# A change to a kernel

A Trainium2 kernel in Tile for eight cores. Each change is traced through the code before it is run; then its result is given, and at the end why.

## The inputs

From the reference program:

~~~python
D_MODEL = 1024
BATCH = 1
SEQ = 2048
DEPTH = 1
N_MIXERS = 2
N_LRU = (DEPTH + N_MIXERS - 1) // N_MIXERS
N_SSD = DEPTH // N_MIXERS
CONV_W = 4
EPS = 1e-6
LRU_WIDTH = D_MODEL
LRU_HEADS = 8
LRU_BLOCK = LRU_WIDTH // LRU_HEADS
LRU_C = 8.0
SSD_D_INNER = 2 * D_MODEL
SSD_HEAD_DIM = 64
SSD_HEADS = SSD_D_INNER // SSD_HEAD_DIM
SSD_GROUPS = 4
SSD_HPG = SSD_HEADS // SSD_GROUPS
SSD_STATE = 128
SSD_CHUNK = 128
SSD_CONV_DIM = SSD_D_INNER + 2 * SSD_GROUPS * SSD_STATE
SSD_IN_DIM = SSD_D_INNER + SSD_CONV_DIM + SSD_HEADS
N_EXPERTS = 16
N_EXPERT_GROUPS = 4
EXPERTS_PER_GROUP = N_EXPERTS // N_EXPERT_GROUPS
TOP_K = 2
D_EXPERT = D_MODEL // 4
kernel_name = "hybrid_rglru_ssd_grouped_moe_adaln"
~~~

The reference program's inputs, by name, type and shape, before any split over the cores:

~~~text
x: bfloat16 [1, 2048, 1024]
c: bfloat16 [1, 1024]
ada_w: bfloat16 [1, 1024, 6144]
ada_b: bfloat16 [1, 6144]
norm1_g: bfloat16 [1, 1024]
norm2_g: bfloat16 [1, 1024]
lru_w_in: bfloat16 [1, 1024, 2048]
lru_conv_w: bfloat16 [1, 4, 1024]
lru_conv_b: bfloat16 [1, 1024]
lru_wa: bfloat16 [1, 8, 128, 128]
lru_ba: bfloat16 [1, 1024]
lru_wx: bfloat16 [1, 8, 128, 128]
lru_bx: bfloat16 [1, 1024]
lru_lambda: bfloat16 [1, 1024]
lru_w_out: bfloat16 [1, 1024, 1024]
ssd_w_in: bfloat16 [0, 1024, 5152]
ssd_conv_w: bfloat16 [0, 4, 3072]
ssd_conv_b: bfloat16 [0, 3072]
ssd_dt_bias: bfloat16 [0, 32]
ssd_a_log: bfloat16 [0, 32]
ssd_d: bfloat16 [0, 32]
ssd_norm_g: bfloat16 [0, 2048]
ssd_w_out: bfloat16 [0, 2048, 1024]
router_w: bfloat16 [1024, 16]
router_b: bfloat16 [16]
moe_w_gate: bfloat16 [1, 16, 1024, 256]
moe_w_up: bfloat16 [1, 16, 1024, 256]
moe_w_down: bfloat16 [1, 16, 256, 1024]
final_norm_g: bfloat16 [1024]
~~~

## The kernel

This version passes the check below. Parts that the changes do not touch are left out, as marked.

~~~python
import math
import concourse.bass as bass
from concourse.libnrt import PhysicalAddress, get_dma_mask_from_physical, logical_to_physical_core_id
from concourse import mybir
BF = mybir.dt.bfloat16
F32 = mybir.dt.float32
I32 = mybir.dt.int32
AF = mybir.ActivationFunctionType
OP = mybir.AluOpType
AX = mybir.AxisListType
EIGHT = ("core_a", "core_b", "hbm")
GROUPS = [list(range(8))]
EPS = 1e-6
TILES = (6, 14)
BATCHES = (2, 2, 1, 1, 1, 1, 1, 1)
# ... lines 16 to 25 left out
def kernel(tc, ins, outs):
# ... lines 27 to 31 left out
    V, S, G, T = nc.vector, nc.scalar, nc.gpsimd, nc.tensor
    ET = mybir.EngineType
    with (
        tc.sbuf_pool(name="const", bufs=1) as cp,
        tc.sbuf_pool(name="wts", bufs=1) as wp,
        tc.sbuf_pool(name="big", bufs=1) as bp,
        tc.sbuf_pool(name="small", bufs=2) as sp,
        tc.tile_pool(name="dr", bufs=1, space=bass.MemoryType.DRAM) as dp,
        tc.psum_pool(name="ps", bufs=4) as pp,
        tc.psum_pool(name="pa", bufs=2) as ap_,
        tc.psum_pool(name="pt", bufs=2) as tp,
        tc.manual_schedule(engines={ET.PE, ET.Activation, ET.DVE, ET.Pool, ET.SP}),
    ):
        def bank(name):
            return pp.tile([128, 512], F32, name=name, tag="bank")
        def abank(name):
            return ap_.tile([128, 512], F32, name=name, tag="acc")
# ... lines 49 to 55 left out
        mx_pool = tc.sbuf_pool(name="mx", bufs=1)
# ... lines 57 to 79 left out
        G.memset(identf[:], 1.0)
        G.affine_select(out=identf[:], in_=identf[:], compare_op=OP.is_equal, fill=0.0, base=0, pattern=[[-1, 128]], channel_multiplier=1)
# ... lines 82 to 97 left out
        for n, nm in ((0, "lru_conv_w"), (4, "lru_conv_b"), (5, "lru_ba"), (6, "lru_bx"), (7, "lru_lambda")):
            src = ins[nm][0] if n == 0 else ins[nm][:, :]
            (G if n in (4, 5, 6) else nc.sync).dma_start(out=rowsB[n : n + src.shape[0], :], in_=src)
# ... lines 101 to 113 left out
        def rstd_from(ss, name):
            ms = sp.tile([128, 1], F32, name=f"ms_{name}", tag="ms")
            V.tensor_scalar(ms[:], ss, 1.0 / 1024, EPS, OP.mult, OP.add)
            r = sp.tile([128, 1], F32, name=f"r_{name}", tag="rstd")
            G.tensor_tensor(r[:], ms[:], mhalf[:], OP.pow)
# ... lines 119 to 127 left out
        def send_in(cc, sems, o, i, **kw):
            r = sems.pop(0)
# ... lines 130 to 139 left out
        def mod_cols(w, brow, name):
            mps = bank(f"modp{name}")
# ... lines 142 to 148 left out
        def normed(h):
            junk = sp.tile([128, 1024], BF, name="junk", tag="junk", bufs=1)
            ss = sp.tile([128, 1], F32, name="ss", tag="ss")
            S.activation(junk[:], xt[h][:], AF.Square, accum_out=ss[:])
            r = rstd_from(ss[:], f"n1{h}")
            xn = sp.tile([128, 1024], BF, name="xn", tag="xn")
# ... lines 155 to 157 left out
        with tc.collective(replica_groups=GROUPS, shared_outs=[hA[0][:], hA[1][:], modA[:]], sems=5, stream="a") as cc:
            sems = list(cc.sems)
            def gather_x(h, xn, between=None):
# ... lines 161 to 164 left out
                for q in range(2):
                    V.tensor_copy(own[:, q], pt[:, :, q * 64 : q * 64 + 64])
                    send_in(cc, sems, hA[h][:, q].rearrange("p (r f) -> p r f", r=8), own[:, q].rearrange("p k t -> p (k t)"), repeat="R p f -> S p R f")
                    if between is not None and q == 0:
# ... lines 169 to 171 left out
            def flip_x(h):
                pt = pp.tile([128, 8, 128], BF, name=f"xT{h}", tag="bank")
# ... lines 174 to 180 left out
            def send_mod():
                mA = mod_cols(adaA, adabA, "A")
                send_in(cc, sems, modA[:], mA[:], repeat="R p f -> S p R f")
# ... lines 184 to 187 left out
            for _ in range(2):
                wp_ = bank("wp_")
                T.matmul(wp_[:], lhsT=win[:, 0, 1, :], rhs=win[:, 0:4, 1, :], start=True, stop=True)
            gather_x(1, xn1)
        mid = tc.collective(replica_groups=GROUPS, shared_outs=[g12[:], modB[:], Vall[:], yr[0][:], yr[1][:], x1d[:, :], meta[:]], sems=11, stream="r")
        rcc = mid.__enter__()
        rsems = list(rcc.sems)
        iota = cp.tile([128, 128], I32, name="iota")
        G.iota(iota[:], pattern=[[1, 128]], base=0, channel_multiplier=0)
        pidx = cp.tile([128, 1], I32, name="pidx")
        G.iota(pidx[:], pattern=[[1, 1]], base=0, channel_multiplier=1)
        qi = cp.tile([128, 16], I32, name="qi")
        G.iota(qi[:], pattern=[[1024, 2], [64, 8]], base=0, channel_multiplier=0)
        thi = cp.tile([128, 8, 4, 17], I32, name="thi")
        G.iota(thi[:], pattern=[[0, 8], [0, 4], [128, 17]], base=0, channel_multiplier=0)
        trif = cp.tile([128, 128], F32, name="trif")
        G.memset(trif[:], 1.0)
        G.affine_select(out=trif[:], in_=trif[:], compare_op=OP.is_ge, fill=0.0, base=0, pattern=[[1, 128]], channel_multiplier=-1)
        ltg = cp.tile([128, 4, 4], F32, name="ltg")
        G.memset(ltg[:], 1.0)
        G.affine_select(out=ltg[:], in_=ltg[:], compare_op=OP.is_gt, fill=0.0, base=0, pattern=[[1, 4], [-1, 4]], channel_multiplier=0)
        condr = mp.tile([128, 8, 128], BF, name="condr")
        G.tensor_copy(condr[:], cond[:, :, None].to_broadcast([128, 8, 128]))
        thr = cp.tile([128, 8, 4, 17], F32, name="thr")
        G.tensor_copy(thr[:], thi[:])
        G.affine_select(out=thr[:, 0:4], in_=thr[:, 0:4], compare_op=OP.is_gt, fill=1e9, base=0, pattern=[[1, 4], [-1, 4], [0, 17]], channel_multiplier=0)
        G.affine_select(out=thr[:, 4:8], in_=thr[:, 4:8], compare_op=OP.is_equal, fill=1e9, base=0, pattern=[[1, 4], [-1, 4], [0, 17]], channel_multiplier=0)
# ... lines 215 to 217 left out
        for _ in range(3):
            wp_ = bank("wp_")
# ... lines 220 to 230 left out
        def scaled_in(t):
            for k in range(8):
                V.tensor_scalar(wins[:, k, t], win[:, k, t], a1[:, k : k + 1], None, OP.mult)
            bps = bank("bps")
# ... lines 235 to 262 left out
        def inproj(s, t):
            if t:
                p = tp.tile([128, 512], F32, name="px", tag="tbank")
            else:
                p = pgs[s] = bank("pg")
# ... lines 268 to 274 left out
        def gelu(s):
            gel[s] = mp.tile([128, 512], BF, name="gel", bufs=4)
            S.activation(gel[s][:], pgs[s][:], AF.Gelu_apprx_tanh, bias=binc[:, 0:1])
        def conv(s):
            c0 = s * 512
            pc = bank("pc")
# ... lines 281 to 283 left out
        def biased(s):
            pc = pcs[s]
            xbs[s] = mp.tile([128, 512], BF, name="xb", bufs=2)
            V.tensor_scalar(xbs[s][:], pc[:], cols[:, 20:21], None, OP.add)
        def gates(s):
            pr, pi = abank("pr"), abank("pi")
            T.matmul(pr[:], lhsT=wax[:, 0, :], rhs=xbs[s][:], start=True, stop=True)
            T.matmul(pi[:], lhsT=wax[:, 1, :], rhs=xbs[s][:], start=True, stop=True)
            prs[s] = (pr, pi)
        def tanhs(s):
            pr, pi = prs[s]
            trs[s] = mp.tile([128, 512], F32, name="tr", bufs=2)
            ti = mp.tile([128, 512], BF, name="ti", bufs=2)
            S.activation(trs[s][:], pr[:], AF.Tanh, scale=0.5, bias=hba[:, 0:1])
            S.activation(ti[:], pi[:], AF.Tanh, scale=0.5, bias=hba[:, 1:2])
            tis[s] = ti
        def gated(s):
            ti = tis[s]
            ixs[s] = mp.tile([128, 512], BF, name="ix", bufs=2)
            V.scalar_tensor_tensor(ixs[s][:], ti[:], 1.0, xbs[s][:], OP.add, OP.mult)
        def decay(s):
            avs[s] = mp.tile([128, 512], F32, name="av", bufs=2)
            S.activation(avs[s][:], trs[s][:], AF.Exp, scale=c1[:], bias=c1b[:])
        def squared(s):
            ws[s] = mp.tile([128, 512], F32, name="w", bufs=2)
            V.scalar_tensor_tensor(ws[s][:], avs[s][:], 1.0 - 2.0**-23, avs[s][:], OP.min, OP.mult)
        def sqrt(s):
            S.activation(ws[s][:], ws[s][:], AF.Ln, scale=-1.0, bias=1.0)
            sqs[s] = mp.tile([128, 512], BF, name="sq", bufs=2)
            S.activation(sqs[s][:], ws[s][:], AF.Exp, scale=0.5, bias=lnh[:])
        hss = {}
        def bv(s):
            b = mp.tile([128, 512], BF, name="bv", bufs=2)
            V.tensor_tensor(b[:], ixs[s][:], sqs[s][:], OP.mult)
            return b
        def scan(s, b):
            hss[s] = mp.tile([128, 512], BF, name="hs", bufs=2)
# ... lines 321 to 328 left out
        def table(name):
            S.preload_act_table_set(name)
        LNEXP, GELU, SILU = "natural_log_exp_and_others", "gelu_apprx_tanh_and_others", "silu_and_others"
        table(GELU)
# ... lines 333 to 354 left out
        first = xbr[0:1, 3:4]
        gate(adaG[0:1, 0, 0:1], first)
        nc.sync.dma_start(out=adaG[:], in_=adaw[:, :, bass.ds(goff, 256)])
        gate(adaB[0:1, 0, 0:1], first)
        nc.sync.dma_start(out=adaB[:], in_=adaw[:, :, bass.ds(pid * 256 + 3072, 256)])
        gate(wown[0:1, 0:1], first)
        nc.sync.dma_start(out=wown[:], in_=ins["lru_w_out"][0, bass.ds(pid * 128, 128), :])
        load_out(0, first)
        load_out(1, first)
# ... lines 364 to 377 left out
        table(LNEXP)
# ... lines 379 to 387 left out
        tki_ = cp.tile([128, 2], I32, name="tki_")
# ... lines 389 to 396 left out
        p31i = cp.tile([128, 1], I32, name="p31i")
# ... lines 398 to 414 left out
        gps = bank("gps")
# ... lines 416 to 430 left out
        table(GELU)
# ... lines 432 to 439 left out
        wt = pp.tile([128, 8, 128], BF, name="wt", tag="bank")
# ... lines 441 to 469 left out
        g1p = bank("g1p")
# ... lines 471 to 481 left out
        table(LNEXP)
        vps = bank("vps")
# ... lines 484 to 488 left out
        lbp = bank("lbp")
# ... lines 490 to 492 left out
        xp = bank("xp")
# ... lines 494 to 506 left out
        for g, k in ((1, 0), (1, 1), (2, 0)):
            fold_g2(g, k, G)
# ... lines 509 to 511 left out
        def residual(h, n):
            if n == 0:
                x1bs[h] = bp.tile([128, 1024], BF, name=f"x1b{h}")
                ss2s[h] = sp.tile([128, 2], F32, name="ss2")
                lps[h] = abank("lp")
            x1b, lp = x1bs[h], lps[h]
            po = bank("po")
            for k in range(8):
                T.matmul(po[:], lhsT=yr[h][:, k, :], rhs=wout[:, k, n * 512 : n * 512 + 512], start=(k == 0), stop=(k == 7))
# ... lines 521 to 523 left out
            pos_[h, n] = po
        def add_residual(h, n):
            x1b, po = x1bs[h], pos_[h, n]
            c = slice(n * 512, n * 512 + 512)
            t1 = sp.tile([128, 512], F32, name="t1")
            V.tensor_tensor(t1[:], po[:], g12[:, 0, c], OP.mult)
            V.tensor_tensor(x1b[:, c], t1[:], xt[h][:, c], OP.add)
        def squares(h, n):
            c = slice(n * 512, n * 512 + 512)
            junk = sp.tile([128, 1024], BF, name="junk", tag="junk", bufs=1)
# ... lines 534 to 537 left out
        def route(h, fill=()):
            fill = list(fill)
            lp, ss2 = lps[h], ss2s[h]
            ss = sp.tile([128, 1], F32, name="ss", tag="ss")
            V.tensor_reduce(ss[:], ss2[:], AX.X, OP.add)
            r = sp.tile([128, 1], F32, name=f"r_n2{h}", tag="rstd")
            S.activation(r[:], ss[:], AF.Ln, scale=1.0 / 1024, bias=epst[:])
            S.activation(r[:], r[:], AF.Exp, scale=-0.5)
            lg = sp.tile([128, 16], F32, name="lg")
# ... lines 547 to 552 left out
            nm = sp.tile([128, 1], F32, name="nm")
            V.tensor_reduce(nm[:], lg[:], AX.X, OP.max, negate=True)
            e = sp.tile([128, 4, 4], F32, name="e")
# ... lines 556 to 560 left out
            gt = sp.tile(shp, F32, name="gt4")
            ge = sp.tile(shp, F32, name="ge4")
# ... lines 563 to 565 left out
            mt = mts[h] = sp.tile([128, 10], BF, name="mt")
# ... lines 567 to 573 left out
            rk = sp.tile([128, 4, 4], F32, name="rk4")
            V.tensor_reduce(rk[:], gt[:], AX.X, OP.add)
            yield
            top = sp.tile([128, 4, 4], F32, name="top")
            V.scalar_tensor_tensor(top[:], rk[:], 1.5, e[:], OP.is_lt, OP.mult)
            yield
            gs = sp.tile([128, 4], F32, name="gs")
            V.tensor_reduce(gs[:], top[:], AX.X, OP.add)
            yield
            gm = sp.tile([128, 1], F32, name="gm")
            V.tensor_reduce(gm[:], gs[:], AX.X, OP.max)
            yield
            eq = sp.tile([128, 4], F32, name="eq")
# ... lines 587 to 589 left out
            cum = sp.tile([128, 4], F32, name="cum")
            V.tensor_tensor_scan(cum[:], ones[:, 0:4], eq[:], 0.0, OP.mult, OP.add)
            yield
            ohf = sp.tile([128, 4], F32, name="ohf")
# ... lines 594 to 598 left out
            g4 = sp.tile([128, 4], F32, name="g4")
# ... lines 600 to 604 left out
        def run(*gens):
            todo = [[g, 0] for g in gens]
            while todo:
                for it in list(todo):
# ... lines 609 to 634 left out
        bv2 = bv(2)
        scan(2, bv2)
        add_residual(0, 1)
        squares(0, 1)
        load_up(3, 0, x1bs[0][0:1, 512:513])
        out_gate(2)
        bv3 = bv(3)
        def second_half():
            scan(3, bv3)
            yield
            out_gate(3)
            exchange(1)
            send_rows(0, 0)
            yield
        run(second_half(), route(0, ((2, 1),)))
        send_rows(0, 1)
        load_up(3, 1, mts[0][0:1, 0:1])
        fold_g2(3, 0)
        fold_g2(3, 1)
        for _ in range(9):
            wp_ = bank("wp_")
            T.matmul(wp_[:], lhsT=ident[:], rhs=hss[2][:], start=True, stop=True)
        for n in range(2):
            residual(1, n)
        add_residual(1, 0)
        squares(1, 0)
        for n, t in fgs.items():
            gate(t[0:1, 0:1], x1bs[1][0:1, 0:1])
            gate(t[32 * n : 32 * n + 1, 0:1], x1bs[1][32 * n : 32 * n + 1, 0:1])
            for m in range(2):
                nc.sync.dma_start(out=t[32 * n * m : 32 * n * m + 32 * n, :], in_=ins["final_norm_g"][m * 512 : m * 512 + 512].rearrange("(o n) -> o n", o=1).to_broadcast([32 * n, 512]))
        def rest_of_second():
            yield 3
            add_residual(1, 1)
            squares(1, 1)
            yield 5
            yield from route(1)
        mx_pool.__exit__(None, None, None)
        with tc.sbuf_pool(name="moe", bufs=1) as kp:
            rA = bp.tile([128, 8, 1024], BF, name="rA", tag="H0")
            rB = kp.tile([128, 2, 1024], BF, name="rB")
            recv = [rA[:, j] for j in range(8)] + [rB[:, j] for j in range(2)]
            ogA = bp.tile([128, 8, 1024], BF, name="ogA", tag="H1")
            ogB = wp.tile([128, 8, 1024], BF, name="ogB", tag="W")
            ogC = kp.tile([128, 4, 1024], BF, name="ogC")
            ogs = [ogA[:, 0:4], ogA[:, 4:8], ogB[:, 0:2], ogB[:, 2:4], ogB[:, 4:6], ogB[:, 6:8], ogC[:, 0:2], ogC[:, 2:4]]
# ... lines 681 to 686 stand in the diff
                m = meta[:, 0:Q]
                oh = (m[:, :, 0:4] if ps == 0 else left[:]).rearrange("p q g -> p g q")
                cps = bank("cps")
                W = 4 * Q
                tot = cps[:, 0:W].rearrange("p (g q) -> p g q", g=4)
                cmt = cps[:, W : 2 * W].rearrange("p (g q) -> p g q", g=4)
                yield "cps"
                T.matmul(tot, lhsT=ones[:], rhs=oh, start=True, stop=True)
                T.matmul(cmt, lhsT=trim[:], rhs=oh, start=True, stop=True)
                inc = kp.tile([128, 4, Q], F32, name=f"inc{ps}")
                V.tensor_tensor_scan(inc[:].rearrange("p g q -> p (g q)"), (rst1, rst0)[ps][:].rearrange("p g q -> p (g q)"), cps[:, 0:W], 0.0, OP.mult, OP.add)
                yield
                R, I0, I1 = ((8, 1, 9), (4, 0, 16))[ps]
                cmp = kp.tile([128, R, 4, I1 - I0], F32, name=f"cmp{ps}")
                V.tensor_tensor(cmp[:], inc[:, None, :, Q - 1 : Q].to_broadcast([128, R, 4, I1 - I0]), thr[:, 0:R, :, I0:I1], (OP.is_ge, OP.is_gt)[ps])
                yield
                base = kp.tile([128, R], F32, name=f"base{ps}")
                V.tensor_reduce(base[:], cmp[:].rearrange("p r g i -> p r (g i)"), AX.X, OP.add)
                yield
                rank_ = kp.tile([128, 4, Q], F32, name=f"rank{ps}")
                V.tensor_tensor(rank_[:], cmt, inc[:], OP.add)
                yield
                pm = kp.tile([128, 4, Q], F32, name=f"pm{ps}")
                V.scalar_tensor_tensor(pm[:], base[:, 0:4, None].to_broadcast([128, 4, Q]), 128.0, rank_[:], OP.mult, OP.add)
                yield
                if ps == 0:
                    lim = kp.tile([128, 4], F32, name="lim")
                    lim2 = kp.tile([128, 4], F32, name="lim2")
                    V.tensor_scalar(lim[:], base[:, 0:4], -128.0, 128.0 * NT, OP.mult, OP.add)
                    yield
                    V.scalar_tensor_tensor(lim2[:], base[:, 4:8], 128.0, lim[:], OP.mult, OP.min)
                    ok = kp.tile([128, 4, Q], F32, name="ok")
                    V.tensor_tensor(ok[:], rank_[:], lim2[:, :, None].to_broadcast([128, 4, Q]), OP.is_le)
                    yield
                    V.tensor_tensor(ok[:], ok[:], oh, OP.mult)
                    yield
                    V.tensor_tensor(pm[:], pm[:], ok[:], OP.mult)
                    yield
                else:
                    V.tensor_tensor(pm[:], pm[:], oh, OP.mult)
                    yield
                pos = kp.tile([128, Q], F32, name=f"pos{ps}")
                V.tensor_reduce(pos[:], pm[:].rearrange("p g q -> p q g"), AX.X, OP.add)
                yield
                posi = kp.tile([128, Q], I32, name=f"posi{ps}")
                V.tensor_scalar(posi[:], pos[:], -1.0, None, OP.add)
                yield
                hl = kp.tile([128, 2, Q], I32, name=f"hl{ps}")
# ... lines 735 to 738 left out
                hlb = kp.tile([128, 2, Q], BF, name=f"hlb{ps}")
                V.tensor_copy(hlb[:], hl[:])
                yield
                ahot = kp.tile([128, Q, NT], BF, name=f"ahot{ps}")
                V.tensor_tensor(ahot[:], iotab[:, None, 0:NT].to_broadcast([128, Q, NT]), hlb[:, 0, :, None].to_broadcast([128, Q, NT]), OP.is_equal)
                yield
                val = kp.tile([128, Q, 6], BF, name=f"val{ps}")
                G.tensor_copy(val[:, :, 0:1], m[:, :, bass.ds(4 + eid, 1)])
                G.tensor_copy(val[:, :, 1], tkf[:, 0:1].to_broadcast([128, Q]))
                G.tensor_copy(val[:, :, 2], tokB[:, 0:Q])
                G.tensor_copy(val[:, :, 3:5], m[:, :, 8:10])
                G.memset(val[:, :, 5:6], -4096.0)
                rr = kp.tile([128, Q, NT, 6], BF, name=f"rr{ps}")
                G.tensor_tensor(rr[:], ahot[:, :, :, None].to_broadcast([128, Q, NT, 6]), val[:, :, None, :].to_broadcast([128, Q, NT, 6]), OP.mult)
                bhot = kp.tile([128, Q, 128], BF, name=f"bhot{ps}")
                for q in range(0, Q, 8):
                    V.tensor_tensor(bhot[:, q : q + 8], iotab[:, None, :].to_broadcast([128, 8, 128]), hlb[:, 1, q : q + 8, None].to_broadcast([128, 8, 128]), OP.is_equal)
                    yield
                yield "srt"
                srt = bank("srt")
                for q in range(Q):
                    T.matmul(srt[:, 0 : NT * 6], lhsT=bhot[:, q, :], rhs=rr[:, q].rearrange("p t v -> p (t v)"), start=(q == 0), stop=(q == Q - 1))
                sv = kp.tile([128, NT, 6], F32, name=f"sv{ps}")
                V.tensor_copy(sv[:].rearrange("p t v -> p (t v)"), srt[:, 0 : NT * 6])
                yield
                me = kp.tile([128, NJ, 6], F32, name=f"me{ps}")
                V.tensor_copy(me[:], sv[:].rearrange("p (j h) v -> p h j v", h=2)[:, bass.ds(half, 1), :, :].rearrange("p o j v -> p (o j) v"))
                yield
                tki = kp.tile([128, NJ], I32, name=f"tki{ps}")
                V.tensor_tensor(tki[:], me[:, :, 1], me[:, :, 2], OP.add)
                d = ds[ps] = dict(me=me, tki=tki, sv=sv, x1=x1d[0:1024, :] if ps == 0 else x1d[:, :])
                yield "tki"
                rs = kp.tile([128, NJ], F32, name=f"rs{ps}")
                V.tensor_tensor(rs[:], me[:, :, 3], me[:, :, 4], OP.add)
                yield
                mine = iotab[0:1, 0:NT].rearrange("p (j h) -> p h j", h=2)[:, bass.ds(half, 1), :].rearrange("p o j -> p j o")
                cmg = kp.tile([1, NJ, 3], F32, name=f"cmg{ps}")
                V.tensor_tensor(cmg[:], mine.to_broadcast([1, NJ, 3]), base[0:1, None, 1:4].to_broadcast([1, NJ, 3]), OP.is_ge)
                yield
                nsf = kp.tile([1, NJ], F32, name=f"nsf{ps}")
                V.tensor_reduce(nsf[:], cmg[:], AX.X, OP.add)
                yield
                ns = kp.tile([1, NJ], I32, name=f"ns{ps}")
                V.tensor_copy(ns[:], nsf[:])
                yield
# ... lines 784 to 789 stand in the diff
            def final_index(ps):
                d, NT = ds[ps], TILES[ps]
                tg = kp.tile([128, NT], F32, name=f"tg{ps}")
                V.tensor_reduce(tg[:], d["sv"][:, :, 1:3], AX.X, OP.add)
                ts = kp.tile([128, NT], I32, name=f"ts{ps}")
                V.scalar_tensor_tensor(ts[:], d["sv"][:, :, 5], 4096.0, tg[:], OP.add, OP.add)
                c = sum(TILES[:ps])
                nc.sync.dma_start(out=tsd[c : c + NT, :].rearrange("t p -> p t"), in_=ts[:])
                for b, nr in enumerate(BATCHES):
                    c = 2 * sum(BATCHES[:b]) - sum(TILES[:ps])
                    if nr == 1 and 0 <= c < NT:
                        tis2[b] = ts[:, c : c + 2]
            def batch_index(b):
                ti = kp.tile([128, 4], I32, name=f"ti{b}")
                tis2[b] = ti[:]
                c = 2 * sum(BATCHES[:b])
                for s in range(2):
                    for t in range(4):
                        p = s * 64 + t * 16
                        nc.sync.dma_start(out=ti[p : p + 16, :], in_=tsd[c + t, :].rearrange("(x s a) -> s a x", s=2, a=16)[s])
            todo = [(ps, j) for ps in range(2) for j in range(TILES[ps] // 2)]
            N = len(todo)
            ds, xg, xns, hTs, pts, ats, acts, regs, pgus = {}, {}, {}, {}, {}, {}, {}, {}, {}
            def fetch(i):
                ps, j = todo[i]
                d = ds[ps]
                xg[i] = kp.tile([128, 1024], BF, name="xg", bufs=5)
                G.indirect_dma_start(out=xg[i][:], out_offset=None, in_=d["x1"], in_offset=bass.IndirectOffsetOnAxis(ap=d["tki"][:, j : j + 1], axis=0))
            def norm(i, on_act=False):
                ps, j = todo[i]
                xns[i] = kp.tile([128, 1024], BF, name="xn2", bufs=2)
                if on_act:
                    S.activation(xns[i][:], xg[i][:], AF.Copy, scale=ds[ps]["rs"][:, j : j + 1])
                    return
                V.tensor_scalar(xns[i][:], xg[i][:], ds[ps]["rs"][:, j : j + 1], None, OP.mult)
            def flip(i, spare=False):
                pts[i] = [pp.tile([128, 8, 128], BF, name=n, tag="bank") if spare else tbank(n) for n in ("ptv", "pts")]
                for k in range(8):
                    T.transpose(pts[i][k % 2][:, k // 2, :], xns[i][:, k * 128 : (k + 1) * 128], ident[:])
            def modulate(i, between=None):
                hTs[i] = [kp.tile([128, 4, 128], BF, name=f"hT{u}", bufs=2) for u in range(2)]
                for k in range(8):
                    if k % 2 == 0:
                        V.tensor_scalar(hTs[i][0][:, k // 2, :], pts[i][0][:, k // 2, :], a2[:, k : k + 1], b2[:, k : k + 1], OP.mult, OP.add)
                        if between is not None:
                            between()
                    else:
                        S.activation(hTs[i][1][:, k // 2, :], pts[i][1][:, k // 2, :], AF.Identity, bias=b2[:, k : k + 1], scale=a2[:, k : k + 1])
            def group_of(i):
                ps, j = todo[i]
                regs[i] = T.value_load(ds[ps]["ns"][0:1, j : j + 1], min_val=0, max_val=3)
            def expert(i):
                pgus[i] = bank("pgu")
                for k in range(8):
                    T.matmul(pgus[i][:], lhsT=hTs[i][k % 2][:, k // 2, :], rhs=wgu[:, bass.ds(regs[i], 1), k, :].rearrange("p o f -> p (o f)"), start=(k == 0), stop=(k == 7))
            def swish(i):
                sl = kp.tile([128, 256], BF, name="sl", bufs=2)
                S.activation(sl[:], pgus[i][:, 0:256], AF.Silu)
                return sl
            def glu(i, sl):
                ps, j = todo[i]
                acts[i] = kp.tile([128, 256], BF, name="act", bufs=2)
                V.scalar_tensor_tensor(acts[i][:], sl[:], ds[ps]["me"][:, j, 0:1], pgus[i][:, 256:512], OP.mult, OP.mult)
            def flip_act(i):
                ats[i] = pp.tile([128, 8, 128], BF, name="at", tag="bank")
                for k in range(2):
                    T.transpose(ats[i][:, k, :], acts[i][:, k * 128 : (k + 1) * 128], ident[:])
            def take_act(i):
                at = ats[i]
                ats[i] = kp.tile([128, 2, 128], BF, name="aT", bufs=2)
                V.tensor_copy(ats[i][:], at[:, 0:2, :])
            e4 = kp.tile([128, 4], F32, name="e4")
            G.memset(e4[:], 0.0)
            G.memset(e4[:, 0:1], 1.0)
            adds = kp.tile([128, 1], F32, name="adds")
            G.tensor_copy(adds[:], e4[:, bass.ds(eid, 1)])
            identx = kp.tile([128, 128], BF, name="identx")
            G.tensor_tensor(identx[:], ident[:], adds[:].to_broadcast([128, 128]), OP.mult)
            def down(i, tail=False):
                po = [bank("pd0"), bank("pd1")]
                if tail:
                    T.matmul(po[1][:], lhsT=identx[:], rhs=xg[i][:, 512:1024], start=True, stop=False)
                for m in range(2):
                    for k in range(2):
                        T.matmul(po[m][:], lhsT=ats[i][:, k, :], rhs=wd[:, bass.ds(regs[i], 1), k, m * 512 : m * 512 + 512].rearrange("p o f -> p (o f)"), start=(k == 0 and not (tail and m)), stop=(k == 1))
                return po
            def give(i, po, tail=False):
                part = kp.tile([128, 1024], BF, name="part", bufs=2)
                for m in range(2):
                    c = slice(m * 512, m * 512 + 512)
                    if tail and m:
                        S.copy(part[:, c], po[m][:])
                    else:
                        V.scalar_tensor_tensor(part[:, c], xg[i][:, c], adds[:], po[m][:], OP.mult, OP.add)
                send_in(cc, sems, recv[i], part[:], rearrange="R (S a) f -> S (R a) f")
            pairs = {}
            for n in (1, 2):
                p = pairs[n] = kp.tile([64 * n, 64 * n], F32, name=f"pair{n}")
                for m in range(2):
                    G.tensor_tensor(p[:, 32 * n * m : 32 * n * m + 32 * n], identf[0 : 64 * n, 0 : 32 * n], identf[0 : 64 * n, 32 * n : 64 * n], OP.add)
            def tf32(name):
                return tp.tile([128, 512], F32, name=name, tag="tbank")
            def collect(b, place=abank):
                nr, first = BATCHES[b], sum(BATCHES[:b])
                n = 64 * nr
                acc = place("acc")
                for j in range(nr):
                    for m in range(2):
                        q = m * nr + j
                        T.matmul(acc[0:n], lhsT=selz[:, 96 - 32 * q : 96 - 32 * q + n], rhs=recv[first + j][:, m * 512 : m * 512 + 512], start=(j, m) == (0, 0), stop=(j, m) == (nr - 1, 1))
                return b, n, acc
            def square(b, n, acc):
                ss = sp.tile([128, 1], F32, name="ss", tag="ss")
                junk = sp.tile([128, 1024], BF, name="junk", tag="junk", bufs=1)
                S.activation(junk[0:n, 0:512], acc[0:n], AF.Square, accum_out=ss[0:n])
                return ss
            def pair_up(n, ss, place=abank):
                pr = place("pair")
                T.matmul(pr[0:n, 0:1], lhsT=pairs[n // 64][:], rhs=ss[0:n], start=True, stop=True)
                return pr
            def final_rstd(n, pr, tail=False):
                r = sp.tile([128, 1], F32, name="rf", tag="rstd")
                if tail:
                    S.activation(r[0:n], pr[0:n, 0:1], AF.Ln, scale=1.0 / 1024, bias=epst[0:n])
                    S.activation(r[0:n], r[0:n], AF.Exp, scale=-0.5)
                    return r
                ms = sp.tile([128, 1], F32, name="msf", tag="ms")
                V.tensor_scalar(ms[0:n], pr[0:n, 0:1], 1.0 / 1024, EPS, OP.mult, OP.add)
                G.tensor_tensor(r[0:n], ms[0:n], mhalf[0:n], OP.pow)
                return r
            def to_first(sem, og, o, nt):
                for arm in tc.SwitchCoreId([ET.Pool], n=128):
                    me = arm.logical % 8
                    first = arm.logical - me
                    masks = [get_dma_mask_from_physical(logical_to_physical_core_id(first + r), logical_to_physical_core_id(first)) for r in range(8)]
                    to = PhysicalAddress.from_phys(logical_to_physical_core_id(first), node_id=0)
                    n, h = (1, 64) if nt == 4 else (nt, 16)
                    for m in range(2):
                        for t in range(n):
                            u, p = (me // 2, me % 2 * 64) if nt == 4 else (t, me * 16)
                            cc.remote_dma(
                                og[p : p + h, u, m * 512 : m * 512 + 512],
                                o[(m * n + t) * h : (m * n + t) * h + h, :],
                                remote_sem=sem,
                                pid=to.pnc,
                                routing_id=to.rid,
                                dma_engine_mask=masks[me],
                            )
                    if me == 0:
                        cc.wait_inc(sem, 2 * n * sum(m.bit_count() for m in masks), acquire=[og])
            def emit(b, n, acc, r):
                o = kp.tile([128, 512], BF, name="o", bufs=2)
                V.scalar_tensor_tensor(o[0:n], acc[0:n], r[0:n], fgs[n // 64][:], OP.mult, OP.mult)
                to_first(sems.pop(0), ogs[b], o, n // 32)
            def weigh(b, n, acc):
                t = kp.tile([128, 512], F32, name="tfg", bufs=2)
                V.tensor_tensor(t[0:n], acc[0:n], fgs[n // 64][:], OP.mult)
                return t
            def emit_last(b, n, t, r):
                o = kp.tile([128, 512], BF, name="o", bufs=2)
                V.tensor_scalar(o[0:n], t[0:n], r[0:n], None, OP.mult)
                to_first(sems.pop(0), ogs[b], o, n // 32)
            def scatter(b, ts):
                for arm in tc.SwitchCoreId([ET.Pool], n=128):
                    if arm.logical % 8:
                        continue
                    for t in ts:
                        i = G.indirect_dma_start(out=out[0], out_offset=bass.IndirectOffsetOnAxis(ap=tis2[b][:, t : t + 1], axis=0), in_=ogs[b][:, t, :], in_offset=None, oob_is_err=False)
                        tc.declare_no_dep(i.ins, group="out", reason="disjoint rows")
                        tc.add_to_no_dep_group("out", i.ins)
# ... lines 960 to 962 left out
            def first_tokens():
                yield from sort(0)
                for i in range(3):
                    fetch(i)
# ... lines 967 to 972 left out
            def warm_pe(n, w=wgu):
                for g in range(n):
                    wp_ = bank("wp_")
                    T.matmul(wp_[:], lhsT=ident[:], rhs=wgu[:, g % 4, 0, :] if g < 4 else wd[:, g % 4, 1, 0:512], start=True, stop=True)
            warm_pe(9)
            for i in range(3):
                group_of(i)
            norm(0)
            flip(0)
            norm(1)
            modulate(0)
            warm_pe(1)
            flip(1, spare=True)
            V.tensor_copy(left[:, 8:16], meta[:, 8:16, 0:4])
            with tc.collective(replica_groups=GROUPS, shared_outs=[rA[:], rB[:], ogA[:], ogB[:], ogC[:]], sems=N + 8, stream="ret") as cc:
                sems = list(cc.sems)
                second = sort(1)
                until(second, "cps")
                def step():
                    next(second)
                def steps(n):
                    for _ in range(n):
                        next(second)
                step()
                expert(0)
                step()
                modulate(1, step)
                steps(3)
                sl = swish(0)
                expert(1)
                steps(2)
                glu(0, sl)
                step()
                sl = swish(1)
                step()
                flip_act(0)
                norm(2)
                take_act(0)
                flip(2)
                until(second, "srt")
                modulate(2)
                step()
                until(second, "tki")
                for i in range(3, 6):
                    fetch(i)
                glu(1, sl)
                give(0, down(0))
                expert(2)
                flip_act(1)
                take_act(1)
                sl = swish(2)
                glu(2, sl)
                until(second, "end")
                part1 = down(1)
                flip_act(2)
                norm(3)
                group_of(3)
                flip(3)
                modulate(3)
                give(1, part1)
                take_act(2)
                norm(4)
                final_index(0)
# ... lines 1036 to 1112 stand in the diff
~~~

## The check

Each version is built for the chip and then run in the instruction-level simulator with its race detector on. The run must end, and the outputs must be finite and agree with the reference within bounds. A version can fail by a data race, a semaphore race, a deadlock, NaN or inf, wrong values, a read of memory that it has not written, or a refusal by the build. The simulator fills memory that was never written with NaN and refuses most reads of bytes that still belong to an earlier tile. Tile gives a tile its slot at its first write; tiles of one tag take their slots in the order in which the code first writes them, while other ready work may be reordered; a deadlock over slots is found when the kernel is built.

## Change 1, to the kernel above

~~~diff
--- before.py
+++ after.py
@@ -681,6 +681,7 @@
             left = cp.tile([128, 16, 4], BF, name="left")
             tsd = dp.tile([sum(TILES), 128], I32, name="tsd")
             tis2 = {}
+            flag = kp.tile([1, 1], I32, name="flag")
             def sort(ps):
                 NT, Q = TILES[ps], (8, 16)[ps]
                 NJ = NT // 2
@@ -784,6 +785,8 @@
                 d.update(rs=rs, ns=ns)
                 if ps == 0:
                     d["rest"] = (oh, ok)
+                else:
+                    G.tensor_scalar(flag[:], sv[0:1, NT - 2, 5:6], -1.0 / 4096, None, OP.mult)
             def leftover(d):
                 oh, ok = d["rest"]
                 V.tensor_tensor(left[:, 0:8].rearrange("p q g -> p g q"), oh, ok[:], OP.subtract)
@@ -1036,77 +1039,91 @@
                 final_index(1)
                 for b in range(2):
                     batch_index(b)
-                done = ss = None
                 behind = {5: (0, range(2)), 6: (0, range(2, 4)), 7: (1, range(2))}
                 gather = {5: 1, 6: 2, 7: 3, 8: 4}
-                for i in range(3, N):
-                    expert(i)
-                    if i + 1 < N:
-                        group_of(i + 1)
-                    sl = swish(i)
-                    if i == N - 1:
-                        table(LNEXP)
-                    if done is not None:
-                        done = (*done, final_rstd(done[1], pair_up(done[1], ss)))
-                    if i == N - 1:
-                        break
-                    flip(i + 1)
+                def rounds(lo, hi, n, done=None, ss=None):
+                    for i in range(lo, hi):
+                        expert(i)
+                        if i + 1 < n:
+                            group_of(i + 1)
+                        sl = swish(i)
+                        if (i, n) == (N - 2, N):
+                            norm(N - 1, True)
+                        if i == n - 1:
+                            table(LNEXP)
+                        if done is not None:
+                            done = (*done, final_rstd(done[1], pair_up(done[1], ss)))
+                        if i == n - 1:
+                            break
+                        flip(i + 1)
+                        glu(i, sl)
+                        modulate(i + 1)
+                        if i == 4:
+                            first = collect(0)
+                            ss = square(*first)
+                        po = down(i - 1)
+                        flip_act(i)
+                        if i == 4:
+                            pr = pair_up(first[1], ss)
+                        if i + 2 < n:
+                            norm(i + 2, True)
+                        fin = collect(gather[i]) if i in gather else None
+                        give(i - 1, po)
+                        take_act(i)
+                        if i + 3 < n:
+                            fetch(i + 3)
+                        if i == 8:
+                            scatter(1, range(2, 4))
+                        if done is not None:
+                            emit(*done)
+                            done = None
+                        if i == 4:
+                            emit(*first, final_rstd(first[1], pr))
+                        if fin is not None:
+                            ss = square(*fin)
+                            done = fin
+                        if i in behind:
+                            scatter(*behind[i])
+                    return i, sl, done, ss
+                def last_round(i, sl, done):
+                    b = i - 4
                     glu(i, sl)
-                    modulate(i + 1)
-                    if i == 4:
-                        first = collect(0)
-                        ss = square(*first)
-                    po = down(i - 1)
+                    scatter(b - 3, range(2, 4) if b == 4 else range(2))
+                    po = down(i - 1, True)
                     flip_act(i)
-                    if i == 4:
-                        pr = pair_up(first[1], ss)
-                    if i + 2 < N:
-                        norm(i + 2, True)
-                    fin = collect(gather[i]) if i in gather else None
-                    give(i - 1, po)
+                    give(i - 1, po, True)
                     take_act(i)
-                    if i + 3 < N:
-                        fetch(i + 3)
-                    if i == 8:
-                        scatter(1, range(2, 4))
-                    if done is not None:
-                        emit(*done)
-                        done = None
-                    if i == 4:
-                        emit(*first, final_rstd(first[1], pr))
-                    if fin is not None:
-                        ss = square(*fin)
-                        done = fin
-                    if i in behind:
-                        scatter(*behind[i])
-                glu(i, sl)
-                scatter(2, range(2))
-                po = down(i - 1, True)
-                flip_act(i)
-                give(i - 1, po, True)
-                take_act(i)
-                f7 = collect(5, tf32)
-                s7 = square(*f7)
-                po = down(i, True)
-                p7 = pair_up(f7[1], s7, tf32)
-                scatter(3, range(2))
-                emit(*done)
-                give(i, po, True)
-                t7 = weigh(*f7)
-                r7 = final_rstd(f7[1], p7, True)
-                emit_last(*f7[0:2], t7, r7)
-                scatter(4, range(2))
-                warm_pe(5)
-                f8 = collect(6, abank)
-                s8 = square(*f8)
-                t8 = weigh(*f8)
-                r8 = final_rstd(f8[1], pair_up(f8[1], s8, abank), True)
-                scatter(5, range(2))
-                emit_last(*f8[0:2], t8, r8)
-                f9 = collect(7, bank)
-                s9 = square(*f9)
-                t9 = weigh(*f9)
-                r9 = final_rstd(f9[1], pair_up(f9[1], s9, bank), True)
-                emit_last(*f9[0:2], t9, r9)
-                scatter(6, range(2))
-                scatter(7, range(2))
+                    f7 = collect(b, tf32)
+                    s7 = square(*f7)
+                    po = down(i, True)
+                    p7 = pair_up(f7[1], s7, tf32)
+                    scatter(b - 2, range(2))
+                    emit(*done)
+                    give(i, po, True)
+                    t7 = weigh(*f7)
+                    r7 = final_rstd(f7[1], p7, True)
+                    emit_last(*f7[0:2], t7, r7)
+                    scatter(b - 1, range(2))
+                    warm_pe(5)
+                    f8 = collect(b + 1, abank)
+                    s8 = square(*f8)
+                    t8 = weigh(*f8)
+                    r8 = final_rstd(f8[1], pair_up(f8[1], s8, abank), True)
+                    scatter(b, range(2))
+                    emit_last(*f8[0:2], t8, r8)
+                    f9 = collect(b + 2, bank)
+                    s9 = square(*f9)
+                    t9 = weigh(*f9)
+                    r9 = final_rstd(f9[1], pair_up(f9[1], s9, bank), True)
+                    emit_last(*f9[0:2], t9, r9)
+                    scatter(b + 1, range(2))
+                    scatter(b + 2, range(2))
+                i, sl, done, ss = rounds(3, N - 2, N - 1)
+                more = nc.values_load(flag[0:1, 0:1], min_val=0, max_val=1)
+                left_sems = list(sems)
+                with tc.If(more == 1, preferred_fallthrough_block=False) as cmp:
+                    fetch(N - 1)
+                    last_round(*rounds(N - 2, N, N, done, ss)[0:3])
+                with cmp.Else():
+                    sems[:] = left_sems
+                    last_round(*rounds(N - 2, N - 1, N - 1, done, ss)[0:3])
~~~

### Trace

1. Hunk by hunk.
- Hunk 1 adds `flag`, a `[1, 1]` I32 tile in pool `kp` (bufs=1, 4 bytes of payload).
- Hunk 2 writes `flag` on `G` at the end of `sort(1)` from `sv[0:1, NT - 2, 5:6]`.
- Hunk 3 turns the round loop into `rounds(lo, hi, n, done, ss)` and the tail into `last_round(i, sl, done)`. It runs rounds 3 to 7 straight, loads `flag` with `values_load`, and traces rounds 8 and 9 under `tc.If`, or round 8 alone under `cmp.Else()`. It touches tags `xg`, `xn2`, `hT*`, `act`, `aT`, `sl`, `part`, `o`, `tfg`, `ss`, `junk`, `ms`, `rstd`, PSUM tags `bank`, `acc`, `tbank`, and the list `sems`.

2. Who writes `flag`? `G.tensor_scalar(flag[:], sv[0:1, NT - 2, 5:6], -1.0 / 4096, None, OP.mult)` has an SBUF input and an SBUF output, so the rule that GpSimd has no PSUM access is not touched. `sv` is written by `V.tensor_copy(sv...)` earlier in the same generator. Column 5 of `val` is -4096.0, so `sv[0, 12, 5]` is -4096 where a token sits in row 0 of tile 12, and 0 otherwise. The product is 1 or 0, exact in I32. `until(second, "end")` runs before `final_index(1)`; its body is left out, but `rs` and `ns` come from the same stretch of the generator.

3. Could cores branch differently, so that one waits on a send another never makes? `sv` column 5 is built from `meta`, which is a shared output, and from `base`, `rank_` and constants. Only `val[:, :, 0:1]` depends on `eid`, and `half` enters only after `sv`. All eight cores therefore hold the same `flag`.

4. Is skipping round 9 correct in value? `todo[9]` is (1, 6), meaning global tiles 12 and 13 of pass 1. Positions are `base * 128 + rank`, packed tile after tile, so an empty row 0 of tile 12 leaves tiles 12 and 13 empty. Their `ts` rows would be 0 + 4096 + 0 = 4096, beyond 2048 rows, and `oob_is_err=False` drops them. Batch 7 contributes nothing then.

5. Rounds 3 to 7 with n = 9.
- i=3: `group_of(4)`, `flip(4)`, `down(2)`, `norm(5)`, `fetch(6)`.
- i=5: `collect(1)`, `fetch(8)`.
- i=6: `norm(8)`, and `fetch(9)` is refused by `9 < 9`.
- i=7: `group_of(8)`, `flip(8)`, `modulate(8)`, `down(6)`, no norm, `fin = collect(3)`, `give(6)`, `take_act(7)`, `emit` of batch 2, `ss = square(...)` for batch 3.

At the branch, these among others are live: `ats[7]`, `hTs[8]`, `xg[7]`, `xg[8]`, `done` = batch 3's accumulator, and its `ss`.

6. If arm: `fetch(9)`, then i=8 with n=10. `norm(9, True)` fires because `(8, 10) == (N - 2, N)`. Next come `flip(9)`, `modulate(9)`, `down(7)`, `collect(4)`, `give(7)`, `take_act(8)`, `scatter(1, range(2, 4))`, and `emit` of batch 3. At i=9: `expert(9)`, `swish`, `table`, rstd of batch 4, break. `last_round` has b = 5, which gives `scatter(2)`, `collect(5)`, 6 and 7. That is the old tail.

7. Else arm: i=8 breaks at `i == n - 1`. `last_round` has b = 4: `scatter(1, range(2, 4))`, `down(7, True)`, `give(7)`, `collect(4)`, `scatter(2)`, `emit` of batch 3, `give(8)`, then batches 5 and 6. The highest receive slot is first = 8, given by round 8. `tis2[4..6]` exist. Values are sound in this arm.

8. Semaphores: does the Else arm pop the right ones? `left_sems = list(sems)` is taken before the If, and `sems[:] = left_sems` restores it, so each arm draws a fresh prefix of the same list. The Else arm leaves two unused; no printed line waits on them.

9. Python dictionaries: does the Else arm see If-arm tiles? `pgus[8]`, `acts[8]` and `ats[8]` are set anew in the Else arm before use. `ats[7]`, `xg[7]`, `xg[8]`, `hTs[8]`, `regs[7]`, `regs[8]`, `done` and `ss` come from before the branch. So names are right, but both arms read tiles whose slots were taken before the branch.

10. Do those slots survive the If arm? Take `ats[i] = kp.tile([128, 2, 128], BF, name="aT", bufs=2)`. Before the branch, the two slots hold `aT` 6 and `aT` 7.
- `take_act(8)` in the If arm takes the slot of 6, whose last reader was `down(6)` at i=7.
- `take_act(9)`, in the If arm's `last_round`, needs the slot of 7.

Tile 7's readers are `down(7)` in the If arm and, later in code, `po = down(i - 1, True)` with i=8 in the Else arm. A slot is freed by a release that depends on every accessor of the tile, so `aT` 9's first write waits for a release that follows an Else-arm matmul. The If is scheduled as one closed unit and the Else directly follows it. Inside the If arm no free slot exists, and the releasing read cannot be brought forward.

11. Is that the only one? PSUM tag `acc` has two slots. Batch 3's accumulator is read in the Else arm by `emit(*done)`, so one slot stays held. The If arm then has one slot for `pair`, batch 4's accumulator, and batch 4's own pair while batch 4's accumulator still awaits `emit`. The third claim of i=9, `pair_up(done[1], ss)`, needs batch 3's slot and meets the same block, earlier than `aT` 9. The small tag `ss` (bufs=2) repeats it: batch 3's `ss` is read by the Else arm's `pair_up`, and in the If arm `square` of batch 4 takes the other slot while that of batch 5 needs batch 3's.

12. Correction on tags that do not block:
- `hT` 9 takes the slot of 7, read only before the branch.
- `xg` 9 takes that of 4, whose last reader `give(4)` ran at i=5.
- `xn2` 9 takes that of 7.
- `act` 9 takes that of 7, flipped at i=7.

In the untouched straight loop, `down(7)` preceded `take_act(9)` and `emit` of batch 3 preceded the next pair, so every release had come in time. In the change those readers stand inside the arms instead.

13. Weighing. Values, cross-core agreement and semaphore choice close. What remains is a claim inside the If arm on slots of `acc`, `ss` and `aT` whose tiles are still read in the Else arm. It holds on every schedule unless releases are counted per arm, which no printed line shows. The forecast is that the build stops with a deadlock over slots, met first at the `acc` claim of round 9.

Verdict before the run: it deadlocks (chance of passing: 27 in 100).

### Result

The version deadlocked.

~~~text
concourse.bass_interp.DeadlockException: Deadlock detected!
Tile pair_3899 (needed by I-3900, InstMatmult from kernel.py::911) is waiting for a slot of tag 'acc' of pool 'pa' (bufs=2); all of that tag's slots are held by acc_2527, acc_3246.
If the tiles on a line above must be live at the same time, raise bufs= for their tag or give some of them another tag.
Core 0, ins I-3903, InstTensorScalarPtr from kernel.py::920 deadlocked waiting for instruction I-3900, InstMatmult from kernel.py::911 to complete in instruction I-3903
Core 0, ins I-3904, InstTensorTensor from kernel.py::921 deadlocked waiting for instruction I-3903, InstTensorScalarPtr from kernel.py::920 to complete in instruction I-3904
Core 0, ins I-3906, InstTensorScalarPtr from kernel.py::855 deadlocked waiting for instruction I-3903, InstTensorScalarPtr from kernel.py::920 to start in instruction I-3906
Core 0, ins I-3907, BassTileSwitchBlock from kernel.py::956 deadlocked waiting for instruction I-3904, InstTensorTensor from kernel.py::921 to start in instruction I-3907
Core 0, ins I-4006, InstMatmult from kernel.py::874 deadlocked waiting for instruction I-3900, InstMatmult from kernel.py::911 to start in instruction I-4006
Core 0, ins I-4007, InstMatmult from kernel.py::877 deadlocked waiting for instruction I-4006, InstMatmult from kernel.py::874 to start in instruction I-4007
Core 0, ins I-4008, InstMatmult from kernel.py::877 deadlocked waiting for instruction I-4007, InstMatmult from kernel.py::877 to start in instruction I-4008
Core 0, ins I-4008, InstMatmult from kernel.py::877 deadlocked waiting for instruction I-4006, InstMatmult from kernel.py::874 to start in instruction I-4008
Core 0, ins I-4009, InstMatmult from kernel.py::877 deadlocked waiting for instruction I-4008, InstMatmult from kernel.py::877 to start in instruction I-4009
Core 0, ins I-4009, InstMatmult from kernel.py::877 deadlocked waiting f
~~~

## Trying a fix

Step 11 found it: `pair_3899` waits on tag `acc` while batch 3's `acc_2527` awaits the Else arm's `emit(*done)` and `acc_3246` is batch 4's. Step 10's `aT` and step 11's `ss` repeat it. Those reads must finish before the branch, since PSUM's eight banks are all allotted.

~~~diff
--- before.py
+++ after.py
@@ -1062,5 +1062,5 @@
                             first = collect(0)
                             ss = square(*first)
-                        po = down(i - 1)
+                        po = down(i - 1) if i < N - 2 else None
                         flip_act(i)
                         if i == 4:
@@ -1069,5 +1069,6 @@
                             norm(i + 2, True)
                         fin = collect(gather[i]) if i in gather else None
-                        give(i - 1, po)
+                        if po is not None:
+                            give(i - 1, po)
                         take_act(i)
                         if i + 3 < n:
@@ -1090,7 +1091,9 @@
                     glu(i, sl)
                     scatter(b - 3, range(2, 4) if b == 4 else range(2))
-                    po = down(i - 1, True)
+                    if i == N - 1:
+                        po = down(i - 1, True)
                     flip_act(i)
-                    give(i - 1, po, True)
+                    if i == N - 1:
+                        give(i - 1, po, True)
                     take_act(i)
                     f7 = collect(b, tf32)
@@ -1099,5 +1102,6 @@
                     p7 = pair_up(f7[1], s7, tf32)
                     scatter(b - 2, range(2))
-                    emit(*done)
+                    if done is not None:
+                        emit(*done)
                     give(i, po, True)
                     t7 = weigh(*f7)
@@ -1120,10 +1124,12 @@
                     scatter(b + 2, range(2))
                 i, sl, done, ss = rounds(3, N - 2, N - 1)
+                give(i, down(i))
+                emit(*done, final_rstd(done[1], pair_up(done[1], ss)))
                 more = nc.values_load(flag[0:1, 0:1], min_val=0, max_val=1)
                 left_sems = list(sems)
                 with tc.If(more == 1, preferred_fallthrough_block=False) as cmp:
                     fetch(N - 1)
-                    last_round(*rounds(N - 2, N, N, done, ss)[0:3])
+                    last_round(*rounds(N - 2, N, N)[0:3])
                 with cmp.Else():
                     sems[:] = left_sems
-                    last_round(*rounds(N - 2, N - 1, N - 1, done, ss)[0:3])
+                    last_round(*rounds(N - 2, N - 1, N - 1)[0:3])
~~~

`down(7)`, `give(7)` and the emit of batch 3 now precede the branch, so `acc`, `ss` and `aT` enter it with no tile that either arm reads. Only `xg` 8 and `hT` 8 still cross; `xg` 9 and `hT` 9 take other slots. The semaphore total stays 18 in the If arm and 16 in the Else arm. The risk left is a fault in sends or waits inside the arms that the deadlock hid. Chance of passing: 62 in 100.

The patched version passed the check.

The build passed; the patched version was not run on a chip. The patch cures the fault, and also orders more than it needs: `down(7)` and `give(7)` no longer follow `expert(8)`, though neither claims nor reads a tile of tag `acc`. "Repeat it" is false: `aT` 8 and batch 4's `ss` free slots in time. "Must finish before the branch" is too strong: the arms' pairs could use `tbank`. "Only" omits `me`, `regs[8]` and `tis2`, which also cross.

## Why change 1 failed

The rule is the message's: a tile waits while all slots of its tag are held. The code supplies the readers: batch 3's accumulator is written before the branch and read inside both arms, and the If with its Else is ordered as one unit. In the passing kernel round 8's `emit(*done)` was the last read of batch 3 and came before round 9's pair. With that emit ahead of the branch, neither arm keeps batch 3's slot.

On a chip. The build stops while the instructions are being ordered, so no program exists and nothing reaches a chip.

The trace in hindsight. The forecast was right. Step 11's `acc` count decided it. The message shows batch 3's slot still held at round 9's pair, after the If arm's own `emit`, which speaks against releases counted per arm. That the reads inside the arms hold it follows from the code, since the message names the held tiles and not their readers.

Step 11's "third claim of i=9" is the arm's third `acc` claim and the first of round 9.

Step 10 is false where it says that `aT` 9 "needs the slot of 7". `down(8, True)` reads `aT` 8 before `take_act(9)` and frees that slot.

Step 11 is also false that batch 5's square "needs batch 3's" `ss`: round 9's `pair_up` has already read batch 4's. Step 13 repeats both claims.

Step 2 leaned on left-out lines.

To carry over. When straight code is split into If and Else arms, list each tile made before the branch and read in either arm or after the branch. Count its slot as taken throughout both arms, then replay each arm's claims of the tag in order, freeing only tiles made in that arm whose last reader has passed.
